# A change to a kernel

A Trainium2 kernel in Tile. Each change is traced through the code before it is run; then its result is given, and at the end why.

## The inputs

From the reference program:

~~~python
D_MODEL = 1024
BATCH = 1
SEQ = 512
DEPTH = 2
N_META = 16
D_MIX = D_MODEL
D_CONV = D_MIX // 2
CONV_WIDTH = 31
N_HEADS = 8
HEAD_DIM = 64
D_ATTN = N_HEADS * HEAD_DIM
N_IDX_HEADS = 8
IDX_DIM = 64
TOPK_MAX = 256
ROPE_THETA = 10000.0
Q_BLOCK = 64
POS_BLOCK = 128
LN_EPS = 1e-5
IDX_SCALE = IDX_DIM ** -0.5
IDX_W_SCALE = N_IDX_HEADS ** -0.5
DEEPNORM_ALPHA = (2.0 * DEPTH) ** 0.25
DEEPNORM_BETA = (8.0 * DEPTH) ** -0.25
IN_SIZES = [D_CONV, D_CONV, D_CONV, D_ATTN, D_ATTN, D_ATTN, D_ATTN,
            N_IDX_HEADS * IDX_DIM, IDX_DIM, N_IDX_HEADS]
D_IN = sum(IN_SIZES)
IN_SPLITS = [sum(IN_SIZES[:i + 1]) for i in range(len(IN_SIZES) - 1)]
DEPTH_2 = 1
ATT_HEADS = 8
ATT_KV_HEADS = 2
ATT_HEAD_DIM = 64
ATT_GROUP = ATT_HEADS // ATT_KV_HEADS
ATT_Q_DIM = ATT_HEADS * ATT_HEAD_DIM
ATT_KV_DIM = ATT_KV_HEADS * ATT_HEAD_DIM
WINDOW = 128
ATT_BLOCK = 128
ROPE_DIM = ATT_HEAD_DIM // 4
ROPE_THETA_2 = 500000.0
GLA_HEADS = 4
GLA_KEY_DIM = D_MODEL // 2
EPS = 1e-6
def setup_inputs(seed=0):
    out = dict(first_inputs(seed))
    for name, value in second_inputs(seed + 1).items():
        if name != "x":
            out[name + "_2"] = value
    return out
def setup_inputs(seed=0):
    import zlib
    import numpy as np
    out = dict(_drawn_inputs(seed))
    spreads = {}
    factors = {'conv_b': 8.0,
     'conv_ln_g': 8.0,
     'conv_ln_b': 8.0,
     'post_ln_g': 2.948,
     'post_ln_b': 2.848,
     'attn_sink_2': 64.0,
     'norm_ple_2': 10.952,
     'gla_gate_up_fwd_2': 4.27,
     'gla_gate_bias_fwd_2': 2.753,
     'gla_gate_up_bwd_2': 5.565,
     'gla_gate_bias_bwd_2': 2.76,
     'gla_norm_2': 4.999,
     'norm_ffn_2': 3.688}
    for name, (base, spread) in spreads.items():
        noise = np.random.default_rng([zlib.crc32(name.encode()), seed]).standard_normal(out[name].shape)
        drawn = base * np.exp(spread * noise) if base else spread * noise
        out[name] = __import__('jax').numpy.asarray(drawn.astype(out[name].dtype))
    for name, factor in factors.items():
        out[name] = (out[name] * factor).astype(out[name].dtype)
    return out
~~~

## The kernel

This version passes the check below. Parts that the changes do not touch are left out, as marked.

~~~python
import contextlib
import itertools
import math
import numpy as np
import concourse.bass as bass
import concourse.tile as tile
from concourse import mybir
F32 = mybir.dt.float32
F32R = mybir.dt.float32r
I32 = mybir.dt.int32
U32 = mybir.dt.uint32
BF16 = mybir.dt.bfloat16
# ... lines 13 to 15 left out
PSUM = bass.MemoryType.PSUM
DRAM = bass.MemoryType.DRAM
D = 1024
S = 512
NM = 16
L = S + NM
KT = D // 128
# ... lines 23 to 26 left out
BIG = 1e30
NEG_MARK = -3e38
WCOL = dict(a=0, g=512, zc=1024, q=1536, k=2048, v=2560, za=3072, qi=3584, kiwi=4096)
def constants():
# ... lines 31 to 38 left out
    fill = np.zeros((128, L), f)
    fill[:, L - 128:] = np.where(c <= p, 0.0, -BIG)
    base = np.eye(128, dtype=f)
    c1 = np.concatenate([cosT, sinT, fill, fill - f(BIG)], 1)
# ... lines 43 to 52 left out
    same = (p // 64) == (c // 64)
    tri_f = np.where(same & (p <= c), 1.0 / 16, 0).astype(f)
    tri_b = np.where(same & (p >= c), 1.0 / 16, 0).astype(f)
    after = np.where(p > c, 1, 0).astype(f)
    wm = np.concatenate([np.where(c >= p, 0, -BIG), np.zeros((128, 128)), np.where(c <= p, 0, -BIG)], 1)
    c2 = np.concatenate([perm, tri_f, tri_b, after, wm, invc[:, None], sgn[:, None]], 1)
    c3 = np.concatenate([np.tile(np.arange(512), (128, 1)), 128 * np.arange(4)[None, :] + p], 1)
    return dict(c_base=base.astype(f), c_1=np.ascontiguousarray(c1, dtype=f), c_2=np.ascontiguousarray(c2, dtype=f),
                c_3=np.ascontiguousarray(c3, dtype=f))
class Net:
    def __init__(self, tc, I, out, dbg=None, upto=99):
# ... lines 64 to 71 stand in the diff
        self.pos = 0
    def levels(self, *names):
        base = max([self.tc.cur_priority] + list(getattr(self, "prio", {}).values()))
        self.prio = {n: base + 20000 * k for k, n in enumerate(names)}
        self.cur = None
    @contextlib.contextmanager
    def lvl(self, name):
        old = self.cur
        self.go(name)
        yield
        self.go(old)
    def go(self, name):
        if self.cur is not None:
            self.prio[self.cur] = self.tc.cur_priority
        self.tc.cur_priority = self.prio[name]
        self.cur = name
    def sb(self, shape, name, tag=None, bufs=None, dt=F32):
        kw = {}
        if bufs is not None:
            kw["bufs"] = bufs
        return self.pool.tile(shape, dt, name=name, tag=tag or name, **kw)
    def ps(self, shape, name="s", tag="s", bufs=4):
        return self.psum.tile(shape, F32, name=name, tag=tag, bufs=bufs)
    def dump(self, name, ap):
        if self.dbg is not None and name in self.dbg:
            self.nc.sync.dma_start(self.dbg[name], ap)
    def bg(self, n):
        for _ in range(min(n, len(self.bgq) - self.pos)):
# ... lines 100 to 102 left out
    def load_w(self, w2d, c0, n, kt=KT, half=False):
        with self.lvl("w"):
            raw = self.sb([128, kt, n], "raw", bufs=3)
            wv = w2d.rearrange("(t p) c -> p t c", p=128)[:, :, c0:c0 + n]
            if half:
                self.nc.sync.dma_start(raw[:, 0:kt // 2], wv[:, kt // 2:])
                self.nc.sync.dma_start(raw[:, kt // 2:], wv[:, 0:kt // 2])
            else:
                self.nc.sync.dma_start(raw, wv)
        return raw
    def split_w(self, raw_view, kt=KT, m=128):
        nc = self.nc
        with self.lvl("w"):
            wh = self.sb([128, kt, m], "wh", bufs=3, dt=F32R)
            wl = self.sb([128, kt, m], "wl", bufs=3, dt=F32R)
            nc.scalar.copy(wh, raw_view)
            nc.vector.tensor_sub(wl, raw_view, wh.bitcast(F32))
        return wh, wl
    def proj(self, w, m, x, kt, segs):
        nc = self.nc
        wh, wl = w
        xh, xl = x
        n = segs[0][1] - segs[0][0]
        ps = self.ps([128, len(segs), 512], "pp", "pp", 2)
# ... lines 127 to 133 left out
    def proj_tiles(self, w2d, c0, ncol, x, kt, segs, half=False):
        for cc in range(0, ncol, 256):
            n = min(256, ncol - cc)
            raw = self.load_w(w2d, c0 + cc, n, kt, half)
# ... lines 138 to 140 left out
    def hilo(self, hi, lo, src):
        self.nc.scalar.copy(hi, src)
        self.nc.vector.tensor_sub(lo, src, hi.bitcast(F32))
    def transposes_to(self, xh, xl, col, src, rows=128):
        nc = self.nc
        for g in range(2):
            ps = self.ps([128, 4, 128], "tp")
# ... lines 148 to 152 left out
    def rope(self, ps, out, cos, sin, rows=128):
# ... lines 154 to 165 left out
        nc.scalar.activation(tmp, x, AF.Tanh, scale=0.5)
# ... lines 167 to 172 left out
    def layer(self, l):
        nc, I = self.nc, self.I
# ... lines 175 to 177 left out
        T = L - q0
# ... lines 179 to 206 left out
        cv = self.sb([128, 4, T], "cv")
# ... lines 208 to 214 left out
        def p_ag(c):
            self.go("ag")
            ps = []
            for n in ("a", "g"):
                raw = self.load_w(w_in, WCOL[n] + 128 * c, 128)
                ps.append(self.proj(self.split_w(raw), 128, hT, KT, fsegs))
            th = self.sb([128, L], "th", "rl", 3)
# ... lines 222 to 229 left out
        def p_idx():
            self.go("idx")
            raw = self.load_w(w_in, WCOL["kiwi"], 72)
# ... lines 233 to 243 left out
            for e, ps in self.proj_tiles(w_in, WCOL["qi"], 512, hT, KT, ((NM, L),)):
                self.rope(ps, qiT[:, e, :], C[:, NM:], SN[:, NM:])
        accs = [self.sb([128, NM + 128 * (i + 1) + 4], "acc", f"acc{i}") for i in range(4)]
        def scores(i):
# ... lines 248 to 263 left out
            for x0 in range(0, 4, hb):
# ... lines 265 to 269 left out
                for p in range(2):
                    rl = self.sb([128, hb, mw], "rl", bufs=3)
# ... lines 272 to 280 left out
        def topk(i):
# ... lines 282 to 296 left out
        qk = self.sb([128, 2, 4, L], "qk")
        qT, kT = qk[:, 0], qk[:, 1]
        v = self.sb([128, 4, 512], "v")
        vM = self.sb([NM, 512], "vM")
# ... lines 301 to 316 left out
                pt = self.ps([128, 4, 128], "tp")
# ... lines 318 to 328 left out
        def attn_meta():
            sm = self.sb([NM, 8, NM], "smm", "up")
# ... lines 331 to 338 left out
            mx = self.sb([NM, 8], "mxm")
# ... lines 340 to 357 left out
        def attn(i):
# ... lines 359 to 369 left out
            mx = self.sb([128, 2, 4], "mx", bufs=2)
# ... lines 371 to 378 left out
            def pv(p, x0, sm):
                pt = self.ps([128, 4, 128], "tp")
# ... lines 381 to 384 left out
                pT = self.sb([128, 4, 128], "pT", bufs=4)
# ... lines 386 to 393 left out
            for x0 in range(0, 4, hb):
# ... lines 395 to 401 left out
                for p in range(2):
                    xs = slice(x0, x0 + hb)
                    sm = big[:, 2 * ((x0 // hb) % 2) + p, :hb * mw].rearrange("p (x k) -> p x k", x=hb)
# ... lines 405 to 426 left out
            for p in range(2):
                pt = self.ps([128, 4, 128], "tp")
                for x in range(4):
                    nc.tensor.transpose(pt[:NM, x, :], smm[:, p, x, :], self.ident)
                pT = self.sb([128, 4, 128], "pT", bufs=4)
# ... lines 432 to 441 left out
        szc = self.sb([128, 4, T], "szc")
# ... lines 443 to 449 left out
                tmp = self.sb([128, T], "th", "rl", 3)
                self.silu2(seg(sza[:, e, :]), ps, seg(tmp))
        def p_zc():
            self.go("rest")
            for e, ps in self.proj_tiles(w_in, WCOL["zc"], 512, hT, KT, qsegs):
                tmp = self.sb([128, T], "th", "rl", 3)
                self.silu2(seg(szc[:, e, :]), ps, seg(tmp))
        phases = dict(ag0=lambda: p_ag(0), ag1=lambda: p_ag(1), ag2=lambda: p_ag(2), ag3=lambda: p_ag(3), idx=p_idx, sc=p_scores, topk=p_topk, k=p_k, q=p_q, v=p_v, att=p_att, za=p_za, zc=p_zc)
        for n in self.seq:
            phases[n]()
        self.go("tail")
# ... lines 461 to 466 left out
        for t in range(nt):
            ps = self.ps([128, 512], "tp")
            for c in range(4):
                nc.tensor.transpose(ps[:tw, c * 128:(c + 1) * 128], cv[:, c, t * tw:(t + 1) * tw], self.ident)
            x = self.sb([128, 512], "xct", "pT" if t < 4 else "rl", 4 if t < 4 else 3)
            nc.scalar.copy(x[:tw], ps[:tw])
            nc.vector.bn_stats(cst[:tw, t, :], ps[:tw])
            nc.vector.bn_aggr(cmv[:tw, t, :], cst[:tw, t, :])
            xt.append(x)
# ... lines 476 to 480 left out
        for c in range(4):
            pr = self.ps([128, ns, 512], "pp", "pp", 2)[:, :, :T // ns]
            for t in range(nt):
                nc.tensor.transpose(pr[:, t // per, (t % per) * tw:(t % per + 1) * tw], xt[t][:tw, c * 128:(c + 1) * 128],
                                    self.ident[:tw, :tw])
            nc.scalar.activation(seg(cv[:, c, :]), pr, AF.Identity, scale=cvec[:, c, 32:33], bias=cvec[:, c, 33:34])
            th = self.sb([128, T], "th", "rl", 3)
            self.silu2(cv[:, c, :], cv[:, c, :], th)
            nc.vector.scalar_tensor_tensor(cv[:, c, :], cv[:, c, :], 0.25, szc[:, c, :], op0=ALU.mult, op1=ALU.mult)
        yc = [self.sb([128, 4, T], n, t, dt=F32R) for n, t in (("ych", "u"), ("ycl", "szc"))]
        for c in range(4):
            self.hilo(yc[0][:, c, :], yc[1][:, c, :], cv[:, c, :])
        ya = [self.sb([128, 4, T], n, "sm", 2, dt=F32R) for n in ("yah", "yal")]
        for col, r, src in rows_out:
            pt = self.ps([128, 4, 128], "tp")
            for k in range(4):
                nc.tensor.transpose(pt[:, k, :r], src[:r, k * 128:(k + 1) * 128], self.ident[:r, :r])
            yt = self.sb([128, 4, 128], "yt", "pT", 4)
# ... lines 499 to 504 stand in the diff
            zM = self.sb([NM, D], "zM")
            stM = self.sb([NM, 8, 6], "stM", "up")
        for e, ps in self.proj_tiles(w_out, 0, D, y, KT, fsegs if q0 == 0 else ((0, S),), half=True):
            ot = self.sb([128, T], "ot", "rl", 3)
            for k in range(2):
                nc.vector.scalar_tensor_tensor(seg(ot), seg(hT[k][:, e, q0:].bitcast(F32)), ALPHA, ps if k == 0 else seg(ot),
                                               op0=ALU.mult, op1=ALU.add)
            ec = slice(e * 128, (e + 1) * 128)
            pt = self.ps([128, 4, 128], "tp")
            for i in range(4):
                c0 = NM - q0 + 128 * i
                nc.tensor.transpose(pt[:, i, :], ot[:, c0:c0 + 128], self.ident)
            nc.scalar.copy(z[:, :, ec], pt)
            for i in range(4):
                nc.vector.bn_stats(st[:, i, e, :], z[:, i, ec])
            if l == 0:
                pm = self.ps([NM, 128], "pm")
                nc.tensor.transpose(pm, ot[:, 0:NM], self.ident)
                nc.scalar.copy(zM[:, ec], pm)
                nc.vector.bn_stats(stM[:, e, :], zM[:, ec])
# ... lines 525 to 533 left out
        if l == 0:
            nc.vector.tensor_scalar(zM, zM, sc[:NM, 4, 0:1], sc[:NM, 4, 1:2], op0=ALU.mult, op1=ALU.add)
        for i in range(4):
            if i % 2 == 0:
                nc.vector.tensor_scalar(z[:, i, :], z[:, i, :], sc[:, i, 0:1], sc[:, i, 1:2], op0=ALU.mult, op1=ALU.add)
            else:
                nc.scalar.activation(z[:, i, :], z[:, i, :], AF.Identity, scale=sc[:, i, 0:1], bias=sc[:, i, 1:2])
        if l == 0:
# ... lines 542 to 545 left out
            for e in range(KT):
                nc.tensor.transpose(pm[:, e, :], zM[:, e * 128:(e + 1) * 128], self.ident[:NM, :NM])
            tm = self.sb([128, KT, NM], "tm", "rl", 3)
            nc.vector.tensor_tensor(tm, pm, gv[:, :, None].to_broadcast([128, KT, NM]), op=ALU.mult)
            nc.vector.tensor_tensor(tm, tm, bv[:, :, None].to_broadcast([128, KT, NM]), op=ALU.add)
            self.hilo(nh[:, :, 0:NM], nl[:, :, 0:NM], tm)
            for e in range(KT):
                pt = self.ps([128, 4, 128], "tp")
                for i in range(4):
                    nc.tensor.transpose(pt[:, i, :], z[:, i, e * 128:(e + 1) * 128], self.ident)
                ptf = pt.rearrange("p a b -> p (a b)")
                nc.scalar.activation(nh[:, e, NM:], ptf, AF.Identity, scale=gv[:, e:e + 1], bias=bv[:, e:e + 1])
                tt = self.sb([128, S], "tt", "rl", 3)
# ... lines 559 to 564 stand in the diff
        nc.scalar.activation(dst, src, AF.Square, accum_out=ss)
        nc.vector.tensor_scalar(ss, ss, 1.0 / D, 1e-6, op0=ALU.mult, op1=ALU.add)
        nc.scalar.activation(ss, ss, AF.Sqrt)
        nc.vector.reciprocal(ss, ss)
        nc.vector.scalar_tensor_tensor(dst, src, ss, gain, op0=ALU.mult, op1=ALU.mult)
    def to_tokens(self, ps, evac):
        nc = self.nc
        t = self.sb([128, S], "tt", "rl", 3)
        nc.scalar.copy(t, ps[:, 0, :])
        pt = self.ps([128, 4, 128], "tp")
        for i in range(4):
            nc.tensor.transpose(pt[:, i, :], t[:, 128 * i:128 * (i + 1)], self.ident)
        evac(pt)
    def rope2_tables(self):
# ... lines 579 to 581 left out
        pi = self.sb([128, S], "pi", "rl", 3, dt=I32)
        nc.sync.dma_start(pi, self.bcast(self.I["positions_2"], 128))
        ang = self.sb([128, S], "ang", "pT", 4)
        nc.vector.tensor_copy(ang, pi)
        nc.vector.tensor_scalar(ang, ang, inv, None, op0=ALU.mult)
        k = self.sb([128, S], "kk", "pT", 4)
        magic = 1.5 * 2.0 ** 23
        nc.vector.tensor_scalar(k, ang, 1.0 / (2 * math.pi), magic, op0=ALU.mult, op1=ALU.add)
        nc.vector.tensor_scalar(k, k, magic, None, op0=ALU.subtract)
        c_1 = 6.28125
        c_2 = float(np.float32(np.round((2 * math.pi - c_1) * 2 ** 20) / 2 ** 20))
        c_3 = 2 * math.pi - c_1 - c_2
# ... lines 594 to 600 left out
        nc.vector.tensor_scalar(ang, ang, math.pi / 2, None, op0=ALU.add)
        nc.vector.tensor_scalar(k, ang, math.pi, -2 * math.pi, op0=ALU.is_gt, op1=ALU.mult)
# ... lines 603 to 605 left out
    def rope2(self, ps, out):
        nc = self.nc
        t = self.sb([128, S], "tt", "rl", 3)
        nc.scalar.copy(t, ps[:, 0, :])
        pr = self.ps([128, S], "prot")
        nc.tensor.matmul(pr, self.c2[:, 0:128], t, start=True, stop=True)
        t1 = self.sb([128, S], "t1", "rl", 3)
# ... lines 613 to 615 left out
    def window_attn(self, n):
# ... lines 617 to 624 left out
        mx = self.sb([128, 2, 4], "mx", bufs=2)
        nm = self.sb([128, 2, 4], "mi", bufs=2)
        ssum = self.sb([128, 8], "ssum", bufs=2)
        sms = [self.sb([128, 4, w], "sm", bufs=2) for _ in range(2)]
# ... lines 629 to 652 left out
        for p in range(2):
            for j in range(b0, b1 + 1):
                pt = self.ps([128, 4, 128], "tp")
                for x in range(4):
                    nc.tensor.transpose(pt[:, x, :], sms[p][:, x, 128 * (j - b0):128 * (j - b0 + 1)], self.ident)
                pT = self.sb([128, 4, 128], "pT", bufs=4)
# ... lines 659 to 663 left out
        ya = self.sb([128, 8, 64], "ya", "ya", 2)
        nc.vector.tensor_tensor(ya, po, ssum[:, :, None].to_broadcast([128, 8, 64]), op=ALU.mult)
        pt = self.ps([128, 4, 128], "tp")
# ... lines 667 to 676 left out
        for _ in range(n):
            next(g, None)
    def gla_fwd(self, i):
        nc = self.nc
        tri = (self.c2[:, 128:256], self.c2[:, 256:384])
        after = self.c2[:, 384:512]
# ... lines 683 to 694 left out
        for d in range(2):
            pb = self.ps([128, 4, 128], "pb")
# ... lines 697 to 739 left out
        po = self.ps([128, 2, 512], "pp", "pp", 2)
# ... lines 741 to 753 left out
    def gla_state(self, d, i, st, new, first):
        nc = self.nc
        pst = self.ps([128, 2, 512], "pp", "pp", 2)
# ... lines 757 to 759 left out
        for h in range(4):
            o = pst[:, h // 2, (h % 2) * 256:(h % 2) * 256 + 256]
            if first:
                nc.scalar.copy(st[:, new, h, :], o)
# ... lines 764 to 766 left out
    def gla_norm(self, i, o):
        nc = self.nc
        ss = self.sb([128, 4], "gss", bufs=2)
# ... lines 770 to 776 left out
        nc.vector.tensor_tensor(ov, ov, ss[:, :, None].to_broadcast([128, 4, 256]), op=ALU.mult)
        nc.sync.dma_start(self.onorm[128 * i:128 * (i + 1)], o)
    def gla_bwd(self):
        nc = self.nc
        sbk = self.sb([128, 2, 4, 256], "sb_", "qi")
        for i in (2, 1, 0):
            op = self.sb([128, 1024], "op", "ya", 2)
# ... lines 784 to 786 left out
            po = self.ps([128, 2, 512], "pp", "pp", 2)
# ... lines 788 to 793 left out
            yield
    def second_block(self):
        nc, I = self.nc, self.I
        w_in = I["w_in_2"][0]
        self.levels("w", "crit", "main", "fill")
        self.go("main")
        seg = ((0, S),)
        self.h1d = self.dram.tile([KT, 128, S], F32, name="h1d")
# ... lines 802 to 808 stand in the diff
        nc.scalar.dma_start(self.sink, self.bcast(I["attn_sink_2"], 128))
        gw = self.sb([16, 128], "gw", "rl", 3)
        for k, n in enumerate(("norm_mix_2", "norm_ffn_2")):
            nc.scalar.dma_start(gw[8 * k:8 * k + 8], I[n].rearrange("o (t p) -> (o t) p", p=128))
        pg = self.ps([128, 2, KT], "pgw")
        nc.tensor.transpose(pg.rearrange("p a b -> p (a b)"), gw, self.ident[:16, :16])
        self.gains = self.sb([128, 2, KT], "gains")
        nc.vector.tensor_copy(self.gains, pg)
        mean = self.sb([128, 1], "mean")
        nc.vector.memset(mean, 1.0 / D)
        h = [self.sb([128, 4, S], "h1", "sm", 2) for _ in range(2)]
        pss = self.ps([128, S], "pss")
        for e in range(KT):
            pt = self.ps([128, 4, 128], "tp")
            for i in range(4):
                nc.tensor.transpose(pt[:, i, :], self.z[:, i, e * 128:(e + 1) * 128], self.ident)
            he = h[e // 4][:, e % 4, :]
            nc.scalar.activation(he, pt.rearrange("p a b -> p (a b)"), AF.Identity, scale=self.lnv[:, 0, e:e + 1],
                                 bias=self.lnv[:, 1, e:e + 1])
            nc.sync.dma_start(self.h1d[e], he)
            sq = self.sb([128, S], "sq", "rl", 3)
            nc.vector.tensor_mul(sq, he, he)
            nc.tensor.matmul(pss, mean.to_broadcast([128, 128]), sq, start=(e == 0), stop=(e == KT - 1))
        rs = self.sb([128, S], "rs2", "pT", 4)
        self.rstd(rs, pss, 1e-6)
        xT = (self.sb([128, KT, S], "xTh", "xh", dt=F32R), self.sb([128, KT, S], "xTl", "xl", dt=F32R))
        for e in range(KT):
            he = h[e // 4][:, e % 4, :]
            nc.vector.scalar_tensor_tensor(he, he, self.gains[:, 0, e:e + 1], rs, op0=ALU.mult, op1=ALU.mult)
            self.hilo(xT[0][:, e, :], xT[1][:, e, :], he)
        self.rope2_tables()
        raw = self.load_w(w_in, 512, 256)
        self.k2 = self.sb([128, S], "k2", "kiT")
        self.v2 = self.sb([128, 4, 128], "v2", "vM")
        self.q2 = self.sb([128, 4, S], "q2", "qi")
        self.rope2(self.proj(self.split_w(raw[:, :, 0:128]), 128, xT, KT, seg), self.k2)
        self.to_tokens(self.proj(self.split_w(raw[:, :, 128:256]), 128, xT, KT, seg), lambda pt: nc.scalar.copy(self.v2, pt))
        wq = w_in[:, 0:512].rearrange("(t p) (k c) -> p t k c", p=128, k=2)
        for j in range(2):
            raw = self.sb([128, KT, 2, 128], "raw", bufs=3)
            for k in range(2):
                nc.sync.dma_start(raw[:, :, k, :], wq[:, :, k, 128 * j:128 * j + 128])
            for x in range(2):
                wh = self.sb([128, KT, 2, 64], "wh", bufs=3, dt=F32R)
                wl = self.sb([128, KT, 2, 64], "wl", bufs=3, dt=F32R)
                nc.scalar.copy(wh, raw[:, :, :, 64 * x:64 * x + 64])
                nc.vector.tensor_sub(wl, raw[:, :, :, 64 * x:64 * x + 64], wh.bitcast(F32))
                w = (wh.rearrange("p t k c -> p t (k c)"), wl.rearrange("p t k c -> p t (k c)"))
                self.rope2(self.proj(w, 128, xT, KT, seg), self.q2[:, 2 * j + x, :])
        self.at = self.sb([128, 2, 4, S], "at", "qk", dt=F32R)
        self.dump("q2", self.q2)
        self.dump("k2", self.k2)
        att = self.steps(*[self.window_attn(n) for n in range(4)])
        raw = self.sb([128, KT, 48], "raw", bufs=3)
# ... lines 863 to 866 left out
        ps = self.proj(self.split_w(raw, m=48), 48, xT, KT, seg)
# ... lines 868 to 876 left out
        for e, ps in self.proj_tiles(w_in, 1280, 512, xT, KT, seg):
# ... lines 878 to 880 left out
        for e, ps in self.proj_tiles(w_in, 1792, 1024, xT, KT, seg):
            def ev(pt, e=e):
                for k in range(2):
                    nc.scalar.copy(self.gv[k][:, :, e * 128:(e + 1) * 128], pt[:, 2 * k:2 * k + 2, :])
            self.to_tokens(ps, ev)
            self.pull(att, 4)
        self.gq = self.sb([128, 4, S], "gq", "u")
        for e, ps in self.proj_tiles(w_in, 768, 512, xT, KT, seg):
            nc.scalar.activation(self.gq[:, e, :], ps[:, 0, :], AF.Copy, scale=128 ** -0.5)
            self.pull(att, 4)
        self.pull(att, 1000)
        self.dump("at", self.at.bitcast(F32))
        self.dec, self.ke = {}, {}
        self.qsb = [self.sb([128, 2, 4, 3, 64], "qsb", "sm", 2) for _ in range(2)]
        self.sf = self.sb([128, 2, 4, 256], "sf", "qi")
        gla = self.steps(*[self.gla_fwd(i) for i in range(4)], self.gla_bwd())
        gnw = self.sb([8, 128], "gnw", "rl", 3)
        nc.scalar.dma_start(gnw, I["gla_norm_2"].rearrange("o (t p) -> (o t) p", p=128))
        pg = self.ps([128, 8], "pgn")
        nc.tensor.transpose(pg, gnw, self.ident[:8, :8])
        gn = self.sb([128, 8], "gn")
        nc.vector.tensor_scalar(gn, pg, 0.5, None, op0=ALU.mult)
        at = (lambda t: self.at[:, 0, t, :], lambda t: self.at[:, 1, t, :])
        ga = self.proj_tiles(w_in, 3872, 1024, xT, KT, seg)
        ya = self.proj_tiles(I["w_branch_attn_2"][0], 0, 1024, at, 4, seg)
        self.pull(gla, 2)
        for e in range(8):
            _, pg = next(ga)
            th = self.sb([128, S], "th", "rl", 3)
            nc.scalar.activation(th, pg[:, 0, :], AF.Tanh, scale=0.5)
            _, py = next(ya)
            nc.vector.scalar_tensor_tensor(th, th, 1.0, py[:, 0, :], op0=ALU.add, op1=ALU.mult)
            nc.sync.dma_start(self.m1d[e], th)
            self.pull(gla, 2)
        self.pull(gla, 1000)
        yg = [[self.sb([128, 4, S], "yg", t, dt=F32R) for t in ts] for ts in (("u", "cv"), ("szc", "qi"))]
        for e, ps in self.proj_tiles(w_in, 2816, 1024, xT, KT, seg):
            ot = self.sb([128, 4, 128], "ot", "pT", 4)
            nc.sync.dma_start(ot, self.onorm.rearrange("(i p) d -> p i d", p=128)[:, :, e * 128:(e + 1) * 128])
            th = self.sb([128, S], "th", "rl", 3)
            sg = self.sb([128, S], "sg", "rl", 3)
            self.silu2(sg, ps[:, 0, :], th)
            pt = self.ps([128, 4, 128], "tp")
            for i in range(4):
                nc.tensor.transpose(pt[:, i, :], ot[:, i, :], self.ident)
            yt = self.sb([128, S], "yt", "rl", 3)
            nc.vector.scalar_tensor_tensor(yt, pt.rearrange("p i t -> p (i t)"), gn[:, e:e + 1], sg, op0=ALU.mult, op1=ALU.mult)
            self.hilo(yg[0][e // 4][:, e % 4, :], yg[1][e // 4][:, e % 4, :], yt)
# ... lines 929 to 936 stand in the diff
            m1 = self.sb([128, S], "m1", "pT", 4)
            nc.sync.dma_start(m1, self.m1d[e])
            _, pg = next(ga)
            th = self.sb([128, S], "th", "rl", 3)
            nc.scalar.activation(th, pg[:, 0, :], AF.Tanh, scale=0.5)
# ... lines 942 to 950 stand in the diff
        NE, CAP = 16, 2 * S // 16
        wr = self.sb([128, KT, NE], "wr", "up")
        nc.scalar.dma_start(wr, I["w_router_2"][0].rearrange("(t p) e -> p t e", p=128))
        nc.vector.tensor_tensor(wr, wr, self.gains[:, 1, :, None].to_broadcast([128, KT, NE]), op=ALU.mult)
# ... lines 955 to 963 stand in the diff
            r = self.sb([128, S], "res", "pT", 4)
            nc.sync.dma_start(r, self.h1d[e])
            nc.vector.tensor_add(r, r, ps[:, 0, :])
            nc.tensor.matmul(pl, wr[:, e, :], r, start=(e == 0), stop=(e == KT - 1))
# ... lines 968 to 974 stand in the diff
        if self.upto < 3:
            return
        self.go("crit")
        lt = self.sb([NE, S], "lt", "acc2")
        nc.scalar.copy(lt, pl)
        mv = self.sb([128, 4, 2], "mv2")
        for i in range(4):
            nc.vector.bn_aggr(mv[:, i, :], st[:, i])
        r2 = self.sb([128, 4], "r2")
        nc.vector.tensor_mul(r2, mv[:, :, 0], mv[:, :, 0])
        nc.vector.tensor_add(r2, r2, mv[:, :, 1])
        self.rstd(r2, r2, 1e-6)
        pl = self.ps([128, 4, NE], "plog")
        for i in range(4):
            nc.tensor.transpose(pl[:, i, :], lt[:, 128 * i:128 * (i + 1)], self.ident[:NE, :NE])
        af = self.sb([128, 4, NE], "af", "taps")
        am = self.sb([128, 4], "am")
        nc.vector.tensor_tensor(af, pl, r2[:, :, None].to_broadcast([128, 4, NE]), op=ALU.mult)
        nc.vector.tensor_reduce(am, af, axis=AX.X, op=ALU.max)
        nc.vector.tensor_tensor(af, af, am[:, :, None].to_broadcast([128, 4, NE]), op=ALU.subtract)
        nc.scalar.activation(af, af, AF.Exp)
        nc.vector.tensor_reduce(am, af, axis=AX.X, op=ALU.add)
        nc.vector.reciprocal(am, am)
        nc.vector.tensor_tensor(af, af, am[:, :, None].to_broadcast([128, 4, NE]), op=ALU.mult)
# ... lines 999 to 1005 stand in the diff
        idx = self.sb([NE, CAP], "idx", "cvec", dt=U32)
        idf = self.sb([NE, 2, CAP], "idf", "acc0")
        for r in range(CAP // 8):
            v8 = vals[:, 0, 8 * r:8 * r + 8]
            nc.vector.max(v8, affT)
            nc.vector.max_index(idx[:, 8 * r:8 * r + 8], v8, affT)
            if r < CAP // 8 - 1:
                nc.vector.match_replace(affT, v8, affT, -1.0)
        nc.vector.tensor_copy(idf[:, 0, :], idx)
        nc.vector.tensor_copy(idf[:, 1, :], idx)
        nc.vector.tensor_scalar(vals[:, 1, :], vals[:, 0, :], 0.5, None, op0=ALU.mult)
        nc.vector.tensor_copy(vals[:, 0, :], vals[:, 1, :])
        self.dump("idx", idf[:, 0, :])
        self.dump("vals", vals[:, 0, :])
        pc = self.ps([128, 2, NE], "pcol")
        nc.tensor.transpose(pc[:, 0, :], idf.rearrange("p a b -> p (a b)"), self.ident[:NE, :NE])
        nc.tensor.transpose(pc[:, 1, :], vals.rearrange("p a b -> p (a b)"), self.ident[:NE, :NE])
        col = self.sb([128, 2, NE], "col")
        nc.vector.tensor_copy(col, pc)
# ... lines 1025 to 1090 stand in the diff
            xf = self.sb([128, len(NAT_T), 128], "xf", ("acc1", "acc2")[j % 2])
            for g in range(2):
                pt = self.ps([128, 4, 128], "tp")
                for k in range(4):
                    e = 4 * g + k
                    nc.tensor.transpose(pt[:, k, :], st["xr"][:, e * 128:(e + 1) * 128], self.ident)
                ptv = pt.rearrange("p t (e c) -> p t e c", e=2)
                self.hilo(xg[:, 4 * g:4 * g + 4, :, 0, :], xg[:, 4 * g:4 * g + 4, :, 1, :], ptv)
                for n, t in enumerate(NAT_T):
                    if t // 4 == g:
                        nc.scalar.copy(xf[:, n, :], pt[:, t % 4, :])
            xgs[j], xfs[j] = xg, xf
        def post_gate(e, ps):
            gl = self.sb([64, D], "glo", "cv")
            nc.scalar.copy(v2(gl), ps[64:128])
            nc.vector.tensor_add(v2(gl), v2(gl), ps[0:64])
            gates[e] = gl
        def post_silu(e):
            th = self.sb([64, D], "th", "zM")
            self.silu2(gates[e], gates[e], th)
        def post_up(e, ps):
            ul = self.sb([64, D], "ulo", "zM")
            nc.scalar.copy(v2(ul), ps[64:128])
            nc.vector.tensor_add(v2(ul), v2(ul), ps[0:64])
            gl = gates.pop(e)
            nc.vector.tensor_mul(gl, gl, ul)
            ph = self.ps([128, KT, 64], "phid")
            for t in range(KT):
                nc.tensor.transpose(ph[:, t, :], gl[:, t * 128:(t + 1) * 128], self.ident[:64, :64])
            hid = self.sb([128, KT, 2, 64], "hid", "ya", 2, dt=F32R)
            self.hilo(hid[:, :, 0, :], hid[:, :, 1, :], ph)
            hf = self.sb([128, len(NAT_T), 64], "hf", "rm", 2)
            for n, t in enumerate(NAT_T):
                nc.scalar.copy(hf[:, n, :], ph[:, t, :])
            hids[e], hfs[e] = hid, hf
        def post_down(e, ps):
            q = e % 2
            if q == 0:
                Ys[e // 2] = (self.sb([128, 2, 2, 512], "Yh", "c1", dt=F32R),
                              [self.sb([128, 512], "Yl", "pT", 4, dt=F32R) for _ in range(2)])
            Yh, Yl = Ys[e // 2]
            nc.scalar.activation(Yh[:, q], ps, AF.Copy, scale=col[:, 1, e:e + 1])
            for s in range(2):
                nc.vector.scalar_tensor_tensor(Yl[s][64 * q:64 * q + 64], ps[0:64, s, :], col[0:64, 1, e:e + 1],
                                               Yh[0:64, q, s, :].bitcast(F32), op0=ALU.mult, op1=ALU.subtract)
        ohts = {}
        def scat_init(j):
            ohts[j] = []
            for cidx in (col[:, 0, 2 * j:2 * j + 1], col[:, 0, 2 * j + 1:2 * j + 2], pcolp[:, j:j + 1]):
                t = self.sb([128, S], "oht", "rl", 3, dt=F32R)
                nc.vector.tensor_scalar(t, iota, cidx, None, op0=ALU.is_equal)
                ohts[j].append(t)
        def scat(j, i, s):
            Yh, Yl = Ys[j]
            ps = self.ps([128, 512], "psc")
            for k, (a, b) in enumerate(zip(ohts[j], (Yh[:, 0, s], Yh[:, 1, s], Yl[s]))):
# ... lines 1147 to 1150 left out
        for e in range(1, NE):
            streams += [("g", e), ("d", e - 1), ("u", e)]
        streams.append(("d", NE - 1))
        start = {st: 8 * k for k, st in enumerate(streams)}
        for j in range(NE // 2):
            st = {}
            at_step(max(start["g", 2 * j] - 22, 0), gather_rows, j, st)
            at_step(max(start["g", 2 * j] - 18, 0), gather_cols, j, st)
        step = 0
        names = {"g": "w_exp_gate_2", "u": "w_exp_up_2", "d": "w_exp_down_2"}
        def run_tasks(k):
            while True:
                due = sorted(t for t in tasks if t[0] <= k)
                if not due:
# ... lines 1165 to 1173 stand in the diff
            wv = I[names[kind]][0, e].rearrange("(t p) f -> p t f", p=128)
            ps = None
            for t in range(KT):
                run_tasks(step + (3 if kind == "d" and e not in hids else 0))
                if t % 2 == 0:
                    raw = chunk(wv[:, t:t + 2, :])
                if ps is None:
                    ps = self.ps([128, 2, 512], "pp", "pp", 2)
                if t in NAT[kind]:
                    n = NAT_T.index(t)
                    lhs = hfs[e][:, n, :] if kind == "d" else xfs[e // 2][:, n, 64 * (e % 2):64 * (e % 2) + 64]
                    for s in range(2):
                        nc.tensor.matmul(ps[0:64, s, :], lhs, raw[:, t % 2, s * 512:(s + 1) * 512], start=False, stop=False)
                else:
                    wh = self.sb([128, D], "wh", bufs=3, dt=F32R)
                    wl = self.sb([128, D], "wl", bufs=3, dt=F32R)
                    self.hilo(wh, wl, raw[:, t % 2, :])
                    lhs = (hids[e][:, t] if kind == "d" else xgs[e // 2][:, t, e % 2]).rearrange("p k c -> p (k c)")
                    for pi, w in enumerate((wh, wl)):
                        for s in range(2):
                            nc.tensor.matmul(ps[:, s, :], lhs, w[:, s * 512:(s + 1) * 512],
                                             start=(t == 0 and pi == 0), stop=(t == KT - 1 and pi == 1))
# ... lines 1196 to 1208 left out
        wv = I["w_ple_gate_2"][0].rearrange("(t p) f -> p t f", p=128)
        wp = []
        for t in range(0, KT, 2):
            raw = chunk(wv[:, t:t + 2, :])
            two = {0: "qk", 2: "xl"}.get(t)
            if two:
                both = self.sb([128, 2, 2, D], "wp", two, dt=F32R)
            for k in range(2):
                w = both[:, k] if two else self.sb([128, 2, D], "wp", ("v", "cv", "sm", "sm")[t + k - 4], 2 if t == 6 else 1, dt=F32R)
                self.hilo(w[:, 0], w[:, 1], raw[:, k, :])
# ... lines 1219 to 1251 stand in the diff
        self.hT = (self.sb([128, KT, L], "hTh", "xh", dt=F32R), self.sb([128, KT, L], "hTl", "xl", dt=F32R))
    def first_block(self):
        nc, I = self.nc, self.I
        self.ident = self.sb([128, 128], "base")
        nc.sync.dma_start(self.ident, I["c_base"])
        z = self.sb([128, 4, D], "z", "qk")
        zM = self.sb([NM, D], "zM")
        nc.sync.dma_start(zM, I["meta_tokens"])
        for i in range(4):
            nc.sync.dma_start(z[:, i, :], I["x"][0, 128 * i:128 * (i + 1), :])
        self.c1 = self.sb([128, 4, L], "c1")
        nc.scalar.dma_start(self.c1, I["c_1"].rearrange("p (a b) -> p a b", a=4))
        self.new_hT()
        self.transposes_to(*self.hT, 0, zM, NM)
        for i in range(4):
            self.transposes_to(*self.hT, NM + 128 * i, z[:, i, :])
        for l in range(2):
            self.cur = None
            self.layer(l)
    def build(self):
        tc = self.tc
        with tc.tile_pool(name="sb", bufs=1) as self.pool, tc.tile_pool(name="ps", bufs=1, space=PSUM) as self.psum, \
                tc.tile_pool(name="dr", bufs=1, space=DRAM) as self.dram:
# ... lines 1275 to 1277 left out
def kernel(**inputs):
# ... lines 1279 to 1282 left out
    arrays, I = {}, {}
    for name, a in list(inputs.items()) + list(constants().items()):
        a = np.ascontiguousarray(a)
        arrays[f"in_{name}"] = a
        I[name] = nc.dram_tensor(f"in_{name}", a.shape, mybir.dt.from_np(a.dtype), kind="ExternalInput").ap()
    out = nc.dram_tensor("out_0", (1, S, D), F32, kind="ExternalOutput").ap()
    with _tile.TileContext(nc) as tc:
        Net(tc, I, out).build()
    r = _run(nc, [arrays], core_ids=[0])
    return r.results[0]["out_0"]
~~~

## The check

Each version is built for the chip and then run in the instruction-level simulator with its race detector on. The run must end, and the outputs must be finite and agree with the reference within bounds. A version can fail by a data race, a semaphore race, a deadlock, NaN or inf, wrong values, a read of memory that it has not written, or a refusal by the build. The simulator fills memory that was never written with NaN and refuses most reads of bytes that still belong to an earlier tile. Tile gives a tile its slot at its first write; tiles of one tag take their slots in the order in which the code first writes them, while other ready work may be reordered; a deadlock over slots is found when the kernel is built. The race detector takes semaphore waits and drains, with what follows from them, as order. Queue order serves between TensorE's matmuls and transposes, except in the row-tile case below; on another engine it does not order a compute instruction's write after an earlier compute instruction's read, whatever the distance. It also counts as data races, when nothing orders them, two engines on one PSUM bank and 32-partition quadrant, reads included; two matmuls from different row tiles of one tiling mode into one bank and quadrant; and two Pool instructions in which different Q7 cores both read or both write the same 16 partitions, the cores being counted from each operand's start partition. A wait on an engine's compute instruction covers its earlier compute instructions. Most reads of SBUF or PSUM bytes last written under another tensor's name are refused, padding included.

## Change 1, to the kernel above

~~~diff
--- before.py
+++ after.py
@@ -64,8 +64,8 @@
         self.tc, self.nc, self.I, self.out, self.dbg = tc, tc.nc, I, out, dbg
         self.upto = upto
         self.bgq = []
-        self.order = ("w", "idx", "tail", "att", "proj", "ag", "topk", "rest", "conv")
-        self.early = ("cv", "sm", "raw", "u", "raw", "szc", "raw", "qi")
+        self.order = ("w", "idx", "tail", "att", "proj", "ag", "topk", "rest", "conv", "fill")
+        self.early = ("cv", "sm", "raw", "u", "raw", "szc", "raw", "qi", "v")
         self.tseq = (1, 2, 3, 0)
         self.seq = ("idx", "sc", "k", "q", "v", "topk", "ag0", "ag1", "ag2", "ag3", "att", "za", "zc")
         self.cur = None
@@ -499,6 +499,8 @@
             nc.vector.tensor_mul(yt[:, :, :r], pt[:, :, :r], sza[:, :, col:col + r])
             self.hilo(ya[0][:, :, col:col + r], ya[1][:, :, col:col + r], yt[:, :, :r])
         y = tuple((lambda t, k=k: ya[k][:, t, :] if t < 4 else yc[k][:, t - 4, :]) for k in range(2))
+        if l == 1:
+            self.embedding_product()
         z = self.sb([128, 4, D], "z", "qk")
         st = self.sb([128, 4, 8, 6], "st")
         if l == 0:
@@ -559,6 +561,35 @@
                 nc.vector.tensor_scalar(tt, ptf, gv[:, e:e + 1], bv[:, e:e + 1], op0=ALU.mult, op1=ALU.add)
                 nc.vector.tensor_sub(nl[:, e, NM:], tt, nh[:, e, NM:].bitcast(F32))
         self.z, self.lnv = z, lnv
+    def embedding_product(self):
+        nc, I = self.nc, self.I
+        old = self.cur
+        self.go("fill")
+        self.pled = self.dram.tile([S, D], F32, name="pled")
+        pt_ = self.sb([128, 4, 256], "ptok", "zM")
+        nc.scalar.dma_start(pt_, I["p_2"][0, 0].rearrange("(i p) d -> p i d", p=128))
+        pT = self.sb([128, 2, 2, S], "pTT", "v", dt=F32R)
+        for t in range(2):
+            ps = self.ps([128, 4, 128], "tp")
+            for i in range(4):
+                nc.tensor.transpose(ps[:, i, :], pt_[:, i, t * 128:(t + 1) * 128], self.ident)
+            self.hilo(pT[:, 0, t, :], pT[:, 1, t, :], ps.rearrange("p a b -> p (a b)"))
+        raw = self.load_w(I["w_ple_2"][0], 0, D, 2)
+        w = [self.sb([128, 2, D], "wple", t, dt=F32R) for t in ("cv", "qi")]
+        for t in range(2):
+            self.hilo(w[t][:, 0], w[t][:, 1], raw[:, t, :])
+        for i in range(4):
+            tk = slice(128 * i, 128 * (i + 1))
+            for s in range(2):
+                ps = self.ps([128, 512], "pple")
+                for t in range(2):
+                    for pi, (a, b) in enumerate(((0, 0), (0, 1), (1, 0))):
+                        nc.tensor.matmul(ps, pT[:, a, t, tk], w[t][:, b, s * 512:(s + 1) * 512], start=(t == 0 and pi == 0),
+                                         stop=(t == 1 and pi == 2))
+                pe = self.sb([128, 512], "pe", "rl", 3)
+                nc.scalar.copy(pe, ps)
+                nc.sync.dma_start(self.pled[tk, s * 512:(s + 1) * 512], pe)
+        self.go(old)
     def rms(self, dst, src, gain):
         nc = self.nc
         ss = self.sb([128, 1], "ss", bufs=2)
@@ -802,7 +833,6 @@
         self.m1d = self.dram.tile([8, 128, S], F32, name="m1d")
         self.opart = [self.dram.tile([128, D], F32, name=f"opart{i}") for i in range(3)]
         self.onorm = self.dram.tile([S, D], F32, name="onorm")
-        self.pled = self.dram.tile([S, D], F32, name="pled")
         self.c2 = self.sb([128, 898], "c2", "c1")
         nc.scalar.dma_start(self.c2, I["c_2"])
         self.sink = self.sb([128, 8], "sink")
@@ -929,8 +959,8 @@
         ygx = (lambda t: yg[0][t // 4][:, t % 4, :], lambda t: yg[1][t // 4][:, t % 4, :])
         for k in range(2):
             self.dump(f"yg{k}", yg[k][0].bitcast(F32))
-        mh = self.sb([128, KT, S], "mh", "qk", dt=F32R)
-        ml = [self.sb([128, 4, S], "ml", "sm", 2, dt=F32R) for _ in range(2)]
+        mh = [self.sb([128, 4, S], "mh", "sm", 2, dt=F32R) for _ in range(2)]
+        ml = [self.sb([128, 4, S], "ml", t, dt=F32R) for t in ("c1", "v")]
         ga = self.proj_tiles(w_in, 4896, 1024, xT, KT, seg)
         ya = self.proj_tiles(I["w_branch_gla_2"][0], 0, 1024, ygx, KT, seg)
         for e in range(8):
@@ -942,9 +972,10 @@
             _, py = next(ya)
             nc.vector.scalar_tensor_tensor(th, th, 1.0, py[:, 0, :], op0=ALU.add, op1=ALU.mult)
             nc.vector.tensor_add(th, th, m1)
-            nc.scalar.activation(mh[:, e, :], th, AF.Copy, scale=0.5)
-            nc.vector.scalar_tensor_tensor(ml[e // 4][:, e % 4, :], th, 0.5, mh[:, e, :].bitcast(F32), op0=ALU.mult, op1=ALU.subtract)
-        mx = (lambda t: mh[:, t, :], lambda t: ml[t // 4][:, t % 4, :])
+            hi = mh[e // 4][:, e % 4, :]
+            nc.scalar.activation(hi, th, AF.Copy, scale=0.5)
+            nc.vector.scalar_tensor_tensor(ml[e // 4][:, e % 4, :], th, 0.5, hi.bitcast(F32), op0=ALU.mult, op1=ALU.subtract)
+        mx = (lambda t: mh[t // 4][:, t % 4, :], lambda t: ml[t // 4][:, t % 4, :])
         self.experts(mx)
     def experts(self, mx):
         nc, I = self.nc, self.I
@@ -955,9 +986,12 @@
         c3 = self.sb([128, 516], "c3", "kiT")
         nc.scalar.dma_start(c3, I["c_3"])
         iota, tokid = c3[:, 0:512], c3[:, 512:516]
-        g2 = self.sb([128, D], "g2", "zM")
-        nc.scalar.dma_start(g2, self.bcast(I["norm_ffn_2"], 128))
+        g2 = [self.sb([128, 512], "g2", t) for t in ("vM", "acc3")]
+        for s in range(2):
+            nc.scalar.dma_start(g2[s], self.bcast(I["norm_ffn_2"][:, s * 512:(s + 1) * 512], 128))
         z = self.sb([128, 4, D], "z1", "xh")
+        zh = self.sb([128, 2, 4, 512], "zh", "xl", dt=F32R)
+        zl = self.sb([128, 2, 4, 512], "zl", "qk", dt=F32R)
         pl = self.ps([NE, S], "plog")
         st = self.sb([128, 4, 8, 6], "st")
         for e, ps in self.proj_tiles(I["w_out_2"][0], 0, D, mx, KT, ((0, S),)):
@@ -968,7 +1002,9 @@
             pt = self.ps([128, 4, 128], "tp")
             for i in range(4):
                 nc.tensor.transpose(pt[:, i, :], r[:, 128 * i:128 * (i + 1)], self.ident)
-            nc.scalar.copy(z[:, :, e * 128:(e + 1) * 128], pt)
+            ec, hc = slice(e * 128, (e + 1) * 128), (slice(None), slice(None), slice(e % 4 * 128, (e % 4 + 1) * 128))
+            nc.scalar.copy(z[:, :, ec], pt)
+            self.hilo(zh[:, e // 4][hc], zl[:, e // 4][hc], pt)
             for i in range(4):
                 nc.vector.bn_stats(st[:, i, e, :], pt[:, i, :])
         self.dump("b2h1", z)
@@ -999,7 +1035,7 @@
         pa = self.ps([NE, 4, 128], "paff")
         for i in range(4):
             nc.tensor.transpose(pa[:, i, :], af[:, i, :], self.ident)
-        affT = self.sb([NE, S], "affT", "acc3")
+        affT = self.sb([NE, S], "affT", "rl", 3)
         nc.vector.tensor_copy(affT, pa.rearrange("p a b -> p (a b)"))
         self.dump("affT", affT)
         vals = self.sb([NE, 2, CAP], "vals", "rm", 2)
@@ -1025,66 +1061,37 @@
         pcolp = self.sb([128, NE // 2], "colp")
         nc.vector.tensor_copy(pcolp[0:64], col[0:64, 0, 0::2])
         nc.vector.tensor_copy(pcolp[64:128], col[64:128, 0, 1::2])
-        pb = self.ps([128, 2, 512], "pp", "pp", 2)
-        for e in range(NE):
-            nc.tensor.matmul(pb[:, e // 8, (e % 8) * 64:(e % 8) * 64 + 64], self.ident[0:NE, e:e + 1].to_broadcast([NE, 128]),
-                             idf[:, 0, :], start=True, stop=True)
-        idxb = self.sb([128, NE * CAP], "idxb", "v")
-        nc.scalar.copy(idxb.rearrange("p (a b) -> p a b", a=2), pb)
-        self.go("main")
-        xn = [self.sb([128, 4, D], n, t, dt=F32R) for n, t in (("xnh", "xl"), ("xnl", "qk"))]
-        for i in range(4):
-            x = self.sb([128, D], "xn", "ya", 2)
-            nc.vector.scalar_tensor_tensor(x, z[:, i, :], r2[:, i:i + 1], g2, op0=ALU.mult, op1=ALU.mult)
-            self.hilo(xn[0][:, i, :], xn[1][:, i, :], x)
-        self.go("fill")
-        pt_ = self.sb([128, 4, 256], "ptok", "cv")
-        nc.scalar.dma_start(pt_, I["p_2"][0, 0].rearrange("(i p) d -> p i d", p=128))
-        pT = self.sb([128, 2, 2, S], "pTT", "c1", dt=F32R)
-        for t in range(2):
-            ps = self.ps([128, 4, 128], "tp")
-            for i in range(4):
-                nc.tensor.transpose(ps[:, i, :], pt_[:, i, t * 128:(t + 1) * 128], self.ident)
-            self.hilo(pT[:, 0, t, :], pT[:, 1, t, :], ps.rearrange("p a b -> p (a b)"))
-        raw = self.load_w(I["w_ple_2"][0], 0, D, 2)
-        w = []
-        for t in range(2):
-            wh = self.sb([128, D], "wh", bufs=3, dt=F32R)
-            wl = self.sb([128, D], "wl", bufs=3, dt=F32R)
-            self.hilo(wh, wl, raw[:, t, :])
-            w.append((wh, wl))
-        for i in range(4):
-            tk = slice(128 * i, 128 * (i + 1))
-            ps = self.ps([128, 2, 512], "pp", "pp", 2)
-            for t in range(2):
-                for pi, (a, b) in enumerate(((0, 0), (0, 1), (1, 0))):
-                    for s in range(2):
-                        nc.tensor.matmul(ps[:, s, :], pT[:, a, t, tk], w[t][b][:, s * 512:(s + 1) * 512],
-                                         start=(t == 0 and pi == 0), stop=(t == 1 and pi == 2))
-            pe = self.sb([128, D], "pe", "ya", 2)
-            nc.scalar.copy(pe.rearrange("p (a b) -> p a b", a=2), ps)
-            nc.sync.dma_start(self.pled[tk], pe)
         self.go("main")
         NAT = {"g": (2, 5), "u": (2, 5), "d": (2, 5)}
         NAT_T = (2, 5)
         v2 = lambda t: t.rearrange("p (a b) -> p a b", a=2)
         xgs, xfs, hids, hfs, gates, Ys = {}, {}, {}, {}, {}, {}
         tasks, order = [], itertools.count()
-        ctags = itertools.chain(self.early, itertools.cycle(("raw", "u", "raw", "szc", "raw", "qi")))
+        ctags = itertools.chain(self.early, itertools.cycle(("raw", "u", "raw", "szc", "raw", "qi", "v")))
         def at_step(k, f, *args):
             tasks.append((k, next(order), f, args))
         def gather_rows(j, st):
+            pb = self.ps([128, 128], "pidb")
+            for k in range(2):
+                e = 2 * j + k
+                nc.tensor.matmul(pb[:, 64 * k:64 * k + 64], self.ident[0:NE, e:e + 1].to_broadcast([NE, 128]), idf[:, 0, :],
+                                 start=True, stop=True)
             oh = self.sb([128, 4, 128], "oh", "up", dt=F32R)
             for i in range(4):
-                nc.vector.tensor_scalar(oh[:, i, :], idxb[:, j * 128:(j + 1) * 128], tokid[:, i:i + 1], None, op0=ALU.is_equal)
+                nc.vector.tensor_scalar(oh[:, i, :], pb, tokid[:, i:i + 1], None, op0=ALU.is_equal)
+            pr = self.ps([128, 1], "pidb")
+            for i in range(4):
+                nc.tensor.matmul(pr, oh[:, i, :].bitcast(F32), r2[:, i:i + 1], start=(i == 0), stop=(i == 3))
+            rg = self.sb([128, 1], "rg", bufs=2)
+            nc.vector.tensor_copy(rg, pr)
             xr = self.sb([128, D], "xr", "ya", 2)
             for s in range(2):
                 ps = self.ps([128, 512], "pgat")
                 for i in range(4):
                     for k in range(2):
-                        nc.tensor.matmul(ps, oh[:, i, :], xn[k][:, i, s * 512:(s + 1) * 512], start=(i == 0 and k == 0),
+                        nc.tensor.matmul(ps, oh[:, i, :], (zh, zl)[k][:, s, i, :], start=(i == 0 and k == 0),
                                          stop=(i == 3 and k == 1))
-                nc.scalar.copy(xr[:, s * 512:(s + 1) * 512], ps)
+                nc.vector.scalar_tensor_tensor(xr[:, s * 512:(s + 1) * 512], ps, rg, g2[s], op0=ALU.mult, op1=ALU.mult)
             st["xr"] = xr
         def gather_cols(j, st):
             xg = self.sb([128, KT, 2, 2, CAP], "xg", "sm", 2, dt=F32R)
@@ -1165,9 +1172,11 @@
                     return
                 tasks.remove(due[0])
                 due[0][2](*due[0][3])
+        def slot():
+            tag = next(ctags)
+            return self.sb([128, 2, D], "rawe", tag, {"raw": 3, "sm": 2}.get(tag, 1))
         def chunk(src):
-            tag = next(ctags)
-            raw = self.sb([128, 2, D], "rawe", tag, {"raw": 3, "sm": 2}.get(tag, 1))
+            raw = slot()
             nc.sync.dma_start(raw, src)
             return raw
         for kind, e in streams:
@@ -1219,33 +1228,44 @@
                 wp.append(w)
         run_tasks(10 ** 9)
         self.dump("b2h2", z)
-        g3 = self.sb([128, D], "g3", "c1")
+        gg = self.sb([128, 2, D], "gg", "raw", 3)
+        g3, g4 = gg[:, 0, :], gg[:, 1, :]
+        gf = I["norm_final_2"]
         nc.scalar.dma_start(g3, self.bcast(I["norm_ple_2"], 128))
+        nc.scalar.dma_start(g4, bass.AP(tensor=gf.tensor, offset=gf.offset, ap=[[0, 128], [1, D]]))
         pes = []
         for i in range(0, 4, 2):
-            pes.append(chunk(self.pled[128 * i:128 * (i + 2)].rearrange("(i p) d -> p i d", p=128)))
-        g4 = self.sb([128, D], "g4", "zM")
-        gf = I["norm_final_2"]
-        nc.scalar.dma_start(g4, bass.AP(tensor=gf.tensor, offset=gf.offset, ap=[[0, 128], [1, D]]))
-        for i in range(4):
-            zi, pe = z[:, i, :], pes[i // 2][:, i % 2, :]
+            pes.append(self.sb([128, 2, D], "pes", "raw", 3))
+            nc.sync.dma_start(pes[-1], self.pled[128 * i:128 * (i + 2)].rearrange("(i p) d -> p i d", p=128))
+        xs = []
+        def gate_in(i):
             x = self.sb([128, D], "xn", "ya", 2)
-            self.rms(x, zi, g3)
+            self.rms(x, z[:, i, :], g3)
             xh = self.sb([128, KT, 128], "xh", "wh", 3, dt=F32R)
             xl = self.sb([128, KT, 128], "xl", "wl", 3, dt=F32R)
             self.transposes_to(xh, xl, 0, x)
+            xs.append((xh, xl))
+        def gate_out(i):
+            zi, pe = z[:, i, :], pes[i // 2][:, i % 2, :]
+            xh, xl = xs[i]
             ps = self.ps([128, 2, 512], "pp", "pp", 2)
             for t in range(KT):
                 for pi, (a, w) in enumerate(((xh, 0), (xl, 0), (xh, 1))):
                     for k in range(2):
                         nc.tensor.matmul(ps[:, k, :], a[:, t, :], wp[t][:, w, k * 512:(k + 1) * 512], start=(t == 0 and pi == 0),
                                          stop=(t == KT - 1 and pi == 2))
-            th = self.sb([128, D], "th", "ya", 2)
+            th = self.sb([128, D], "th", "zM" if i % 2 else "c1")
             nc.scalar.activation(v2(th), ps, AF.Tanh, scale=0.5)
             nc.vector.scalar_tensor_tensor(pe, th, 1.0, pe, op0=ALU.add, op1=ALU.mult)
             nc.vector.scalar_tensor_tensor(zi, pe, 0.5, zi, op0=ALU.mult, op1=ALU.add)
             self.rms(pe, zi, g4)
             nc.sync.dma_start(self.out[0, 128 * i:128 * (i + 1), :], pe)
+        gate_in(0)
+        gate_in(1)
+        for i in range(4):
+            if i < 2:
+                gate_in(i + 2)
+            gate_out(i)
     def bcast(self, ap, n):
         return bass.AP(tensor=ap.tensor, offset=ap.offset, ap=[[0, n]] + [list(x) for x in ap.ap[1:]])
     def new_hT(self):
~~~

### Trace

1. The diff, hunk by hunk.
   - `order` gains "fill", and `early` gains "v".
   - Layer 1 calls `embedding_product` between `y` and `z`. It uses tags zM, v, raw, cv, qi, rl, PSUM tag s and DRAM `pled`.
   - `pled` leaves `second_block`.
   - `mh` moves to sm (2 slots), and `ml` to c1 and v.
   - `g2` becomes two halves in vM and acc3. `zh` and `zl` take xl and qk.
   - The `w_out_2` loop adds a `hilo` of `pt`.
   - `affT` moves to rl.
   - `idxb`, `xn` and the old embedding block go. `gather_rows` builds its own broadcast and scales rows after the gather. `ctags` cycles over seven tags.
   - `slot` is factored out of `chunk`.
   - The tail puts `gg` and `pes` in raw, pipelines `gate_in`/`gate_out`, and puts `th` in zM and c1.

2. Priority names. Does `self.go("fill")` find a key in layer 1? `go` reads `self.prio[name]`. `self.order` now has "fill"; the `levels` call of `layer` is in left-out lines, and its use of `self.order` cannot be confirmed there. `lvl("w")` inside restores "fill", and `go(old)` restores the caller. `second_block` calls `levels` afresh from the maximum priority, so nothing goes backwards.

3. Sizes in `embedding_product`. `ptok` is 4*256*4 = 4096 B, equal to `zM`. `pTT` is 2*2*512*4 = 8192 B, equal to `v`. `wple` is 8192 B; cv holds at least 4*512*4 = 8192. `raw` is [128, 2, 1024], 8192 B, equal to 8*256*4. `pple` is 512 fp32, one bank.

4. Are the old owners finished? `cv` is last read by the `hilo` into `yc`, above the call. `v` serves attention, and `qiT` serves the scores; both come earlier in the text. `zM` was last used in layer 0. `sza` is read in the `rows_out` loop, also above. Tiles held across the call include `ya` (sm), `yc` (u, szc) and `hT` (xh, xl), none of which it requests. The three rl slots rotate through `pe`, each released by its DMA. Every wait points backwards in text order, so low priority delays work without closing a cycle.

5. Embedding arithmetic. For each i and s, six matmuls run: start at t=0, pi=0 and stop at t=1, pi=2. The operand pairs are (hi,hi), (hi,lo), (lo,hi), as in the removed code. The DMAs cover 4*2 blocks of [128, 512], which is all of `pled`. The later `pes` reads name the same DRAM tile, so Tile's dependency orders them.

6. `mh`, `ml`. qk previously held `mh`; now `zl` follows `self.at` there, whose last reader is the attention branch projection. sm held `qsb`, read by the gla generators drained by `pull(gla, 1000)`. c1 held `c2`, whose readers (`tri`, `after`, the window mask, rope) are also finished; 8192 B fits in 8448. The lambdas cover t=0, 3, 4, 7 as halves 0, 0, 1, 1. `yg` occupies u, cv, szc and qi, so there is no overlap.

7. `zh`, `zl`. Each is 2*4*512*4 = 16384 B, under 8*528*4 = 16896. For e=0, `hc` picks columns 0:128 of half 0; for e=5, 128:256 of half 1; for e=7, 384:512 of half 1. Each slice is [128, 4, 128], matching `pt`. After eight trips every element is written. `tensor_sub` has one PSUM input and one SBUF input, within the rule of the Trainium skill's PSUM page. xl still held `xT[1]`, last read by the 4896 projection, before this loop in the text.

8. `g2` halves are 2048 B each; vM is 2048 and acc3 is 532*4 = 2128. The AP slice keeps two dims, so `bcast` gives [[0,128],[1,512]] with offset 0 or 512. `affT` has left acc3, which otherwise would have waited for ever on the live `g2[1]`. `xf` uses acc1 and acc2, so acc0 keeps `idf`, now read up to j=7.

9. `gather_rows`. `pb` takes two K=16 matmuls into columns 0:64 and 64:128. Both carry start=True. Does the second one's bit clearing damage the first? The PSUM page of the Trainium skill states that only bits are cleared, not data, and nothing accumulates later in `pb`. Both use the same row tile. The DVE compare reads PSUM with an SBUF scalar, giving one-hots. `pr` sums four fp32 matmuls of exact zeros and ones with `r2`, giving each slot its token's rstd. `rg` is copied to SBUF, then `ps * rg * g2[s]` has one PSUM tensor. The result equals gathering z*r2*g2.

10. Do later scatters into `z` alter what is gathered? The gather reads `zh` and `zl`, a snapshot before any scatter, so late j values remain correct.

11. Chunk tags against the persistent `wp`. Experts use 48 streams * 4 = 192 chunks, indices 0 to 191. Gate chunks are 192 to 195. After nine early entries the position is (k-9) mod 7: 183 gives 1 (u), 184 gives 2 (raw), 185 gives 3 (szc), 186 gives 4 (raw). `wp` takes v at t=4 and is never released before the tail; would chunk 195 want v? It wants raw. The suspected deadlock does not exist. cv and sm occur only in `early`. Chunk 8 in v follows `ml[1]`, which is released after the projection.

12. Tail. raw has three slots: `gg`, `pes[0]`, `pes[1]`, and nothing requests a fourth. `xh`/`xl` have three slots: inputs 0, 1 and 2 are made, output 0 is issued, then input 3 takes the slot of 0. ya has two slots, and `x` dies at its transposes. c1 held `Yh`, finished after `run_tasks(10 ** 9)`; zM held `ulo`/`th`. `th` needs 4096 B in each. `g3` and `g4` are separate written halves.

13. PSUM remains tag s with four banks plus pp with two pairs, eight in all. `rg` adds only two tiny slots.

14. Weighing. The riskiest new access is the `wp` tile in v beside the extended tag cycle, closed by index 195 landing on raw. Second is the late read of `idf`, with acc0 having no later printed user that would wait for it. Remaining doubt lies in left-out tags and the `levels` call. The forecast is that the version passes.

Verdict before the run: it passes the check (chance of passing: 86 in 100).

### Result

The version passed the check.

## Why change 1 passed

A near version deadlocked:

~~~text
DeadlockException: Deadlock detected!
Tile oht_12124 (needed by I-12125, InstTensorScalarPtr from kernel.py::1148) is waiting for a slot of tag 'rl' of pool 'sb' (bufs=3); all of that tag's slots are held by oht_11602, oht_11604, oht_11606.
Tile Yh_11383 (needed by I-11386, InstActivation from kernel.py::1139) is waiting for a slot of tag 'c1' of pool 'sb' (bufs=1); all of that tag's slots are held by zl_10538.
Tile pp_11578 (needed by I-11583, InstMatmult from kernel.py::1209) is waiting for a slot of tag 'pp' (without tag= or offset=, a tile's tag is its name) of pool 'ps' (bufs=2); all of that tag's slots are held by pp_11299, pp_11512.
[cut]
~~~

From that version to this one (the hunks that bear on the fault; 6 others are left out):

~~~diff
--- before.py
+++ after.py
@@ -66,5 +66,5 @@
         self.bgq = []
         self.order = ("w", "idx", "tail", "att", "proj", "ag", "topk", "rest", "conv", "fill")
-        self.early = ("cv", "sm", "raw", "u", "raw", "szc", "raw", "qi", "qk")
+        self.early = ("cv", "sm", "raw", "u", "raw", "szc", "raw", "qi", "v")
         self.tseq = (1, 2, 3, 0)
         self.seq = ("idx", "sc", "k", "q", "v", "topk", "ag0", "ag1", "ag2", "ag3", "att", "za", "zc")
@@ -960,6 +960,6 @@
         for k in range(2):
             self.dump(f"yg{k}", yg[k][0].bitcast(F32))
-        mh = self.sb([128, KT, S], "mh", "qk", dt=F32R)
-        ml = [self.sb([128, 4, S], "ml", "sm", 2, dt=F32R) for _ in range(2)]
+        mh = [self.sb([128, 4, S], "mh", "sm", 2, dt=F32R) for _ in range(2)]
+        ml = [self.sb([128, 4, S], "ml", t, dt=F32R) for t in ("c1", "v")]
         ga = self.proj_tiles(w_in, 4896, 1024, xT, KT, seg)
         ya = self.proj_tiles(I["w_branch_gla_2"][0], 0, 1024, ygx, KT, seg)
@@ -991,5 +992,5 @@
         z = self.sb([128, 4, D], "z1", "xh")
         zh = self.sb([128, 2, 4, 512], "zh", "xl", dt=F32R)
-        zl = [self.sb([128, 4, 512], "zl", t, dt=F32R) for t in ("c1", "v")]
+        zl = self.sb([128, 2, 4, 512], "zl", "qk", dt=F32R)
         pl = self.ps([NE, S], "plog")
         st = self.sb([128, 4, 8, 6], "st")
@@ -1067,6 +1068,5 @@
         xgs, xfs, hids, hfs, gates, Ys = {}, {}, {}, {}, {}, {}
         tasks, order = [], itertools.count()
-        ctags = itertools.chain(self.early, itertools.cycle(("raw", "u", "raw", "szc", "raw", "qi", "qk")))
-        late = []
+        ctags = itertools.chain(self.early, itertools.cycle(("raw", "u", "raw", "szc", "raw", "qi", "v")))
         def at_step(k, f, *args):
             tasks.append((k, next(order), f, args))
~~~

The easiest place to break is the lifetime of `zl`. Every `gather_rows(j, st)` reads it, the last being scheduled 22 steps before expert 14's gate stream. `post_down` first writes `Yh` in tag "c1" after expert 0's down product.

The near version put `zl[0]` in "c1", which has one slot. Its message shows `Yh_11383` waiting for "c1", held by `zl_10538`. That slot frees only after the last gather, whose later work stands behind work that needs `Yh`. The `pp` and `oht` waits are likely its effects: PSUM tiles from down products stay unread, and scatters keep their `oht` tiles.

Here `zl = self.sb([128, 2, 4, 512], "zl", "qk", dt=F32R)` takes a slot whose next printed user is `wp` at `t == 0`, after the expert streams. The cycle of `ctags` uses "v" instead of "qk", so no chunk asks for it. "c1" holds `ml[0]`, dead after the `w_out_2` projection, before any `Yh`. The deciding rule, from the check text and the message: a tag's slot passes on only when its holder's readers are done.

On a chip. No chip run of this version is shown, and a pass in the simulator leaves that open.

The trace in hindsight. The forecast was right. Step 11 tested the tag cycle against the lasting `wp` tile; its 183 to 186 are values of k-9 for chunks 192 to 195, and u, raw, szc, raw recount correctly. What it left unsaid is the near fault: steps 6 and 7 gave the old owner of its slot and the size of `zl`, but never asked who next wants "qk" while the gathers still read it, nor named `Yh` as the next owner of "c1" after `ml[0]`. Steps 2 and 4 rested partly on left-out lines (`levels` in `layer`, the tags of `qiT`), and step 11 on the unprinted first streams. The pass settles those doubts for the build and simulator.

To carry over. When a change makes a tile live across a long software-pipelined loop, list every later user of its single-slot tag and check that none is first written before the tile's last reader.
